# A change to a kernel

A Trainium2 kernel in raw Bass. Each change is traced through the code before it is run; then its result is given, and at the end why.

## The inputs

From the reference program:

~~~python
D_MODEL = 2048
BATCH = 1
SEQ = 512
DEPTH = 2
D_MIX = D_MODEL
N_GROUPS = 4
GROUP_W = D_MIX // N_GROUPS
ROPE_THETA = 500000.0
NORM_EPS = 1e-6
Q_BLOCK = 128
RW_HEAD = 64
RW_HEADS = GROUP_W // RW_HEAD
RW_DECAY_LORA = 32
RW_A_LORA = 32
RW_V_LORA = 32
RW_GN_EPS = 64e-5
RW_COLS = 3 * GROUP_W + RW_DECAY_LORA + RW_A_LORA
ML_HEADS = 4
ML_HEAD = GROUP_W // ML_HEADS
ML_CONV = 4
ML_CHUNK = 64
ML_COLS = 4 * GROUP_W + 2 * ML_HEADS
MLA_HEADS = 4
MLA_V = GROUP_W // MLA_HEADS
MLA_NOPE = 128
MLA_ROPE = 64
MLA_QK = MLA_NOPE + MLA_ROPE
MLA_Q_LORA = 384
MLA_KV_LORA = 256
MLA_COLS = MLA_Q_LORA + MLA_KV_LORA + MLA_ROPE
DA_HEADS = 4
DA_V = GROUP_W // DA_HEADS
DA_QK = DA_V // 2
DA_ROT = DA_QK // 4
DA_COLS = 3 * GROUP_W
IN_WIDTHS = (D_MIX, RW_COLS, ML_COLS, MLA_COLS, DA_COLS)
N_IN = sum(IN_WIDTHS)
kernel_name = 'hybrid_rwkv7_mlstm_mla_diffattn_parallel_heads'
~~~

The reference program's inputs, by name, type and shape:

~~~text
x: float32 [1, 512, 2048]
norm_g: float32 [2, 2048]
w_in: float32 [2, 2048, 7944]
w_out: float32 [2, 2048, 2048]
branch_beta: float32 [2, 4]
rw_mu: float32 [2, 1600]
rw_w0: float32 [2, 512]
rw_w_up: float32 [2, 32, 512]
rw_a0: float32 [2, 512]
rw_a_up: float32 [2, 32, 512]
rw_v0: float32 [1, 512]
rw_v_dn: float32 [1, 512, 32]
rw_v_up: float32 [1, 32, 512]
rw_k_k: float32 [2, 512]
rw_k_a: float32 [2, 512]
rw_r_k: float32 [2, 8, 64]
rw_ln_w: float32 [2, 512]
rw_ln_b: float32 [2, 512]
ml_conv_w: float32 [2, 4, 1024]
ml_conv_b: float32 [2, 1024]
ml_i_b: float32 [2, 4]
ml_f_b: float32 [2, 4]
ml_norm_g: float32 [2, 512]
mla_q_norm_g: float32 [2, 384]
mla_kv_norm_g: float32 [2, 256]
mla_w_q_b: float32 [2, 384, 768]
mla_w_kv_b: float32 [2, 256, 1024]
mla_q_g: float32 [2, 192]
mla_k_g: float32 [2, 192]
da_q_g: float32 [2, 64]
da_k_g: float32 [2, 64]
da_lq1: float32 [2, 64]
da_lk1: float32 [2, 64]
da_lq2: float32 [2, 64]
da_lk2: float32 [2, 64]
da_sub_g: float32 [2, 128]
~~~

## The kernel

This version passes the check below. Parts that the changes do not touch are left out, as marked.

~~~python
from contextlib import ExitStack
import math
import numpy as np
import concourse.bass as bass
from concourse import mybir
BF16 = mybir.dt.bfloat16
F32 = mybir.dt.float32
F32R = mybir.dt.float32r
ALU = mybir.AluOpType
ACT = mybir.ActivationFunctionType
AX = mybir.AxisListType.X
P = 128
D, T, DEPTH = 2048, 512, 2
NT = T // P
KT = D // P
G = 512
EPS = 1e-6
GN_EPS = 64e-5
HEADS = 4
RW_CHUNK = 64
NCH = T // RW_CHUNK
LEVELS = (2, 4, 8, 16, 32)
MASKED = -1e30
VAR_MIN = 1e-36
Z0 = 0
RW0 = D
RW_COLS = 3 * G + 64
# ... lines 28 to 30 left out
N_IN = DA0 + 3 * G
LANE = 32
PIECES = (
# ... lines 34 to 45 left out
NG = len(PIECES)
TOKEN_MAJOR = (G_MLV, G_DAV)
KV1, KPE_LORA, GATES = (4 * G_MISC + j for j in range(3))
STEPS = NG * KT
EARLY_K = 12
OUT_PARTS = ((0, EARLY_K), (EARLY_K, KT))
OUT = [(4 * q + c, c, k, k == k0, k == k1 - 1) for q, (k0, k1) in enumerate(OUT_PARTS) for c in range(4) for k in range(k0, k1)]
TAIL = 4 * (len(OUT_PARTS) - 1)
TAIL_K = KT - EARLY_K
EARLY = sum(q < TAIL for q, *_ in OUT)
ALL_STEPS = STEPS + len(OUT)
HI_FIRST, HI_LAST = 2 * KT, STEPS + EARLY + 4
N_RAW, N_SPLIT = 6, 4
SPLIT_AHEAD = STEPS + EARLY + 2
LOADED_AHEAD = SPLIT_AHEAD + N_RAW
STORE_LATER = KT + N_RAW + N_SPLIT - 3
Y_LOADS = STEPS - KT + 3 + N_RAW + N_SPLIT
def tiles_of(g):
    return 3 if g == G_MISC else 4
ROWS_OF_MEAN = (slice(0, 3), slice(3, 4))
PROJ_TILES = [(n, m) for n in range(STEPS) for m in range(tiles_of(n // KT))]
OUT_TILES = [(n, m) for n in range(STEPS, STEPS + EARLY) for m in range(4)]
FILL = dict(
# ... lines 69 to 76 left out
    da_osq=(3, 4, 3, 3), da_gate=(9, 8, 9, 10))
COLS, _at = {}, 0
for _name, _n in (("rw_mu", 13), ("rw_w0", 4), ("rw_a0", 4), ("rw_v0", 4), ("rw_k_k", 4), ("rw_k_a", 4),
                  ("rw_r_k", 4), ("rw_ln_w", 4), ("rw_ln_b", 4), ("ml_conv_w", 32), ("ml_conv_b", 8),
                  ("ml_norm_g", 4), ("mla_q_norm_g", 3), ("mla_kv_norm_g", 2), ("mla_q_g", 2),
                  ("mla_k_g", 2), ("da_q_g", 1), ("da_k_g", 1), ("da_q_g_swapped", 1), ("da_k_g_swapped", 1), ("da_sub_g", 1), ("norm_g", 16),
                  ("gate_bias", 1), ("lambdas", 4)):
    COLS[_name] = _at
    _at += _n
N_PAR = _at
CONST = {}
_at = 0
for _name, _n in (("ident", P), ("ones", P), ("bones", P), ("eps", 2),
                  ("mask_b", P), ("mask_k", P), ("levels", 5 * 64), ("level1", 64), ("reset", T),
                  ("eye64", 64),
                  ("neg", P), ("rot_mla", 64), ("cos_mla", T), ("sin_mla", T),
                  ("cos_da", T), ("sin_da", T),
                  ("late", T), ("sel_u4", 4)):
    CONST[_name] = (_at, _n)
    _at += _n
N_CONST = _at
ALWAYS = CONST["mask_b"][0]
RW_CONST = (ALWAYS, CONST["neg"][0])
LA_CONST = (CONST["rot_mla"][0], CONST["cos_da"][0])
DA_CONST = (CONST["cos_da"][0], CONST["late"][0])
ML_CONST = (CONST["late"][0], N_CONST)
SWAPPED = np.concatenate([np.arange(8, 16), np.arange(0, 8), np.arange(16, 64)])
def constants():
    c = np.zeros((P, N_CONST), np.float32)
    def put(name, a):
        c[:a.shape[0], CONST[name][0]:CONST[name][0] + a.shape[1]] = a
    r, q = np.arange(P)[:, None], np.arange(P)[None, :]
    put("ident", np.eye(P))
    put("ones", np.ones((P, P)))
    same = r // 64 == q // 64
    put("bones", same * 1.0)
    put("eps", np.tile(np.array([[EPS, GN_EPS]]), (P, 1)))
    s, t = r % 64, np.arange(64)[None, :]
    strict, incl = s < t, s <= t
    put("mask_b", np.concatenate([strict * 1.0, incl * -1.0], 1))
    put("mask_k", np.concatenate([strict * 1.0, incl * 1.0], 1))
    put("levels", np.concatenate([
        (s // (2 * b) == t // (2 * b)) & (s // b % 2 == 1) & (t // b % 2 == 0) for b in LEVELS], 1) * 1.0)
    put("level1", ((t == s + 1) & (s % 2 == 0)) * 1.0)
    put("reset", np.tile((np.arange(T) % RW_CHUNK != 0) * 1.0, (P, 1)))
# ... lines 122 to 124 left out
    def tables(rot):
        inv = theta ** (-np.arange(0, rot, 2, dtype=np.float32) / np.float32(rot))
        ang = np.arange(T, dtype=np.float32)[:, None] * inv[None, :]
        return np.cos(ang).T.astype(np.float32), np.sin(ang).T.astype(np.float32)
# ... lines 129 to 131 left out
    def rotation(n, half, block):
        m = np.zeros((n, n), np.float32)
        for b in range(0, n, block):
            for j in range(half):
                m[b + half + j, b + j] = -1.0
                m[b + j, b + half + j] = 1.0
        return m
# ... lines 139 to 151 left out
def parameters(given):
    table = np.zeros((P, DEPTH, N_PAR + 4), np.float32)
    def put(name, layer, values, at=0):
        first = COLS[name]
        table[at:at + values.shape[1], layer, first:first + values.shape[0]] = values.T
# ... lines 157 to 171 left out
        for at, name in ((0, "ml_i_b"), (32, "ml_f_b")):
# ... lines 173 to 177 left out
LATER_LAYERS = dict(FILL, rw_first=14, rw_lora=(7, *FILL["rw_lora"][1:]))
def planned(counts):
    left, plan = PROJ_TILES + OUT_TILES, {}
    def place(name, h=0, j=0, through=None):
        if through is None:
            n = counts[name][h] if isinstance(counts[name], tuple) else counts[name]
        else:
            n = sum(step < (through + 1) * KT for step, _ in left)
        plan[name, h, j] = left[:n]
        del left[:n]
        assert name[:3] == "da_" or all(step < STEPS for step, _ in plan[name, h, j]), name
# ... lines 189 to 241 left out
PLANS = (planned(FILL), planned(LATER_LAYERS))
def tiles_before(g):
    return 4 * g - (g > G_MISC)
def out_end(q):
    return STEPS + sum(r <= q for r, *_ in OUT)
def z_tile(tile):
    return 4 * (G_Z_RW, G_Z_ML, G_Z_LA, G_Z_DA)[tile // 4] + tile % 4
def build(nc, a, out):
    with ExitStack() as ctx:
        def sb(name, shape, dt=F32):
            return ctx.enter_context(nc.sbuf_tensor(name, shape, dt))
        def sem(name):
            return ctx.enter_context(nc.semaphore(name))
        h_hi = sb("h_hi", [P, KT, T], F32R)
        h_lo = sb("h_lo", [P, KT, T], F32R)
        raw = sb("raw", [P, N_RAW, G])
        w_hi = sb("w_hi", [P, N_SPLIT, G], F32R)
        w_lo = sb("w_lo", [P, N_SPLIT, G], F32R)
        always = sb("always", [P, ALWAYS])
        par_all = sb("par_all", [P, DEPTH, N_PAR + 4])
        par = sb("par", [P, N_PAR + 4])
        mask_ident = sb("mask_ident", [P, P], BF16)[:]
        neg = sb("neg", [P, P], BF16)[:]
        small = sb("small", [P, 80])
        v_first = sb("v_first", [P, 4, T])
        stage = sb("stage", [P, 4, T])
        ARENA = 24528
        arena = sb("arena", [P, ARENA])
        def carve(at, *shape):
            n = int(np.prod(shape))
            assert at + n <= ARENA, (at, n)
            v = arena[:, at:at + n]
            if len(shape) == 2:
                v = v.rearrange("p (a b) -> p a b", a=shape[0])
            if len(shape) == 3:
                v = v.rearrange("p (a b c) -> p a b c", a=shape[0], b=shape[1])
            return v
        class Region:
            def __init__(self, at=0):
                self.at = at
            def __call__(self, *shape):
                v = carve(self.at, *shape)
                self.at += int(np.prod(shape))
                return v
        def const(name, region=None, first=0):
            at, n = CONST[name]
            return (always if region is None else region)[:, at - first:at - first + n]
        ps_proj = ctx.enter_context(nc.psum_tensor("ps_proj", [P, 4, 512], F32))
        ps = ctx.enter_context(nc.psum_tensor("ps", [P, 4, 512], F32))
        p_dram = nc.dram_tensor("projected", (4 * NG, P, T), F32, kind="Internal").ap()
        y_hi_dram = nc.dram_tensor("gated_hi", (EARLY_K, P, T), F32, kind="Internal").ap()
        y_lo_dram = nc.dram_tensor("gated_lo", (EARLY_K, P, T), F32, kind="Internal").ap()
        rows_dram = nc.dram_tensor("gate_rows", (HEADS, 2, T), F32, kind="Internal").ap()
        x_dram = out[0].rearrange("(i p) d -> p i d", p=P)
        ident, ones, bones = const("ident"), const("ones"), const("bones")
        eps_col, gn_eps_col = const("eps")[:, 0:1], const("eps")[:, 1:2]
        x_tok = carve(ARENA - NT * D, NT, D)
        def col(name, j=0):
            return par[:, COLS[name] + j:COLS[name] + j + 1]
        beta = par[:, N_PAR:N_PAR + 4]
        lam4 = par[:, COLS["lambdas"]:COLS["lambdas"] + 4]
# ... lines 303 to 316 left out
        rg = Region()
# ... lines 318 to 330 left out
        rw_bonus = rg(T)
        rw_abv = rg(NT, 2, P)
        rw_bnT, rw_ktT, rw_vT = rg(NT, P), rg(NT, P), rg(NT, P)
        rw_gb, rw_gk = rg(8, P), rg(8, P)
        rw_wup, rw_vup = rg(G), rg(G)
        rw_vdn = rg(4, 32)
        rw_z, rw_yo = rg(T), rg(T)
        rw_wl = rg(NCH)
        rw_vmean = rg(NT, 2)
        ml_early = rg.at
        r2 = Region(reused)
        rw_xt, rw_x, rw_y, rw_pu = r2(8, 64), r2(8, 64), r2(8, 64), r2(8, P)
        assert r2.at <= reused + 3 * T + 5 * T
# ... lines 344 to 354 left out
        rg = Region()
# ... lines 356 to 361 left out
        la_wq, la_wq_pe = rg(3, G), rg(3, 256)
        la_wkv = rg(2, 1024)
        la_rs_at = rg.at
        la_rs = rg(2, T)
        la_rsk, la_rq = carve(la_rs_at, T), carve(la_rs_at + T, NT)
        la_rskq = carve(la_rs_at, T + NT)
        la_peg, la_per, la_pesq = rg(T), rg(T), rg(T)
        la_v = rg(NT, G)
        la_hsq = rg(3, T)
        la_q, la_qp, la_k = rg(T), rg(T), rg(T)
        la_kp, la_tmp = rg(T), rg(T)
        la_pt = rg(NT, T)
        la_z, la_yo, la_e = rg(T), rg(T), rg(T)
        la_mx, la_sum = rg(NT), rg(NT)
        la_qs = rg(T)
        rot_mla = const("rot_mla", la_const, LA_CONST[0])
        cos_mla, sin_mla = const("cos_mla", la_const, LA_CONST[0]), const("sin_mla", la_const, LA_CONST[0])
        rg = Region()
        da_const = rg(DA_CONST[1] - DA_CONST[0])
        cos_da, sin_da = const("cos_da", da_const, DA_CONST[0]), const("sin_da", da_const, DA_CONST[0])
# ... lines 382 to 386 left out
        da_rsk, da_rq = carve(da_rs_at, T), carve(da_rs_at + T, 2 * NT)
        da_p_at = rg.at
        da_p = rg(4, T)
        da_qk = carve(da_p_at, 2, T)
        da_sw = stage[:, 0:2, :]
        da_a = rg(NT, T)
        da_pt = rg(NT, T)
        da_o, da_osq, da_ors = da_rsk, rg(T), rg(T)
        da_z, da_yo, da_e = rg(T), rg(T), rg(T)
        da_mx, da_sum = rg(4), rg(8)
        da_p_first = da_pt[:, 0:2, :].rearrange("p a (b c) -> p (a b) c", b=2)
        x_junk = da_pt[:, 0:2, :].rearrange("p a b -> p (a b)")
        assert rg.at <= ARENA - NT * D, rg.at
        rg = Region()
        above_rw = Region(ml_early)
        ml_const = above_rw(ML_CONST[1] - ML_CONST[0])
        ml_lanes = above_rw(2, T)
        ml_gt, ml_sg = ml_lanes[:, 0, :], ml_lanes[:, 1, :]
        ml_rows = above_rw(2, T)
        ml_in = rg(2, T + 3)
        ml_acc = rg(2, T)
        ml_sil = rg(2, T)
        ml_v = rg(NT, G)
        ml_ucol = rg(NT, 4)
        ml_mn = rg(2, 2, T)
# ... lines 412 to 414 left out
        ml_h, ml_den, ml_sq = rg(T), rg(T), rg(T)
# ... lines 416 to 421 left out
        s_setup, s_masks_ready = sem("setup_loaded"), sem("masks_ready")
# ... lines 423 to 529 left out
        s_ml_rows_stored = sem("ml_rows_stored")
        s_ml_rows_loaded = sem("ml_rows_loaded")
        s_ml_max = sem("ml_max")
        s_ml_w_exp = sem("ml_w_exp")
        s_ml_scores_mm = sem("ml_scores_mm")
        s_ml_s_ready = sem("ml_s_ready")
        s_ml_num_mm = sem("ml_num_mm")
        s_ml_den_mm = sem("ml_den_mm")
        s_ml_h_var = sem("ml_h_var")
        s_ml_squares = sem("ml_squares")
        s_ml_h_sum = sem("ml_h_sum")
        s_ml_h_rs = sem("ml_h_rs")
        s_ml_o_tanh = sem("ml_o_tanh")
        s_da_row_max = sem("da_row_max")
        s_da_scores_mm = sem("da_scores_mm")
# ... lines 545 to 563 left out
        def steps_of_weights():
            for g, pieces in enumerate(PIECES):
                for k in range(KT):
                    yield "w_in", k, pieces
            for _, c, k, *_ in OUT:
                yield "w_out", k, [(c * G, G)]
# ... lines 570 to 575 left out
        for layer in range(DEPTH + 1):
# ... lines 577 to 585 left out
            with nc.Block() as block:
                @block.sync
                def _(sp):
                    def store_group(g):
                        for m in range(tiles_of(g)):
                            rows = 2 * LANE if g == G_MISC and m == 2 else P
                            sp.wait_ge(s_proj_copied, tiles_before(g) + m + 1)
                            sp.dma_start(p_dram[4 * g + m, 0:rows], stage[0:rows, m, :]).then_inc(s_stored[m], 16)
                    if not tail:
                        for i in range(NT):
# ... lines 596 to 642 left out
                def _(pe):
# ... lines 644 to 673 left out
                    def out_product(n, i, bank):
                        _, _, k, first, last_k = OUT[n - STEPS]
                        w1, w2 = w_hi[:, n % N_SPLIT, :], w_lo[:, n % N_SPLIT, :]
                        y1, y2 = h_hi[:, k, i * P:(i + 1) * P], h_lo[:, k, i * P:(i + 1) * P]
                        for j, (lhsT, rhs) in enumerate(((y1, w1), (y1, w2), (y2, w1))):
                            last = mm(bank[:, i, :], lhsT, rhs, start=(first and j == 0),
                                      stop=(last_k and j == 2))
                        if i == 3:
                            last.then_inc(s_split_used, 1)
                        elif last_k:
                            last.then_inc(s_out_done, 1)
                    def out_early(n, i):
                        q, c, k, first, _ = OUT[n - STEPS]
                        if i == 0:
                            pe.wait_ge(s_raw_split, base + n + 1)
                            if c == 0:
                                pe.wait_ge(s_y_loaded[k // 3], 32)
                        if first:
                            if q:
                                pe.wait_ge(s_out_added, tail * 16 + 4 * (q - 1) + i + 1)
                            elif i == 0:
                                pe.wait_ge(s_proj_copied, tiles_before(NG))
                        out_product(n, i, ps_proj)
                    def fill(name, h=0, j=0):
                        for n, m in plan[name, h, j]:
                            (project if n < STEPS else out_early)(n, m)
# ... lines 700 to 711 left out
                                out_product(n, i, (ps, ps_proj)[c % 2])
                    if not body:
                        return
                    if tail:
                        pe.wait_ge(s_out_added, 12)
                    else:
                        pe.wait_ge(s_setup, 16)
                    for i in range(NT):
                        if not tail:
                            pe.wait_ge(s_x_loaded[i], 16)
                        for k in range(4):
                            last = turn(ps[:, k, i * P:(i + 1) * P], x_tok[:, i, k * P:(k + 1) * P], ident)
                            if i == NT - 1:
                                last.then_inc(s_x_turned, 1)
                    for n, tiles in enumerate(ROWS_OF_MEAN):
                        pe.wait_ge(s_rs_diag, n + 1)
                        mm(ps_proj[:, n, tiles.start * P:tiles.stop * P], ones, rs_diag[:, tiles, :],
                           start=True, stop=True).then_inc(s_rs_mm, 1)
                    pe.wait_ge(s_rs_ready, 2)
                    for k in range(4, KT):
                        pe.wait_ge(s_h_scaled, k - 3)
# ... lines 733 to 774 left out
                    for h in range(HEADS):
# ... lines 776 to 809 left out
                        for i in range(NT):
                            qs = slice(i * P, (i + 1) * P)
                            mm(ps[:, i, qs], mask_ident, neg, start=False, stop=True).then_inc(s_scores_mm, 1)
                        fill("la_probs", h)
                        pe.wait_ge(s_probs_ready, h + 1)
# ... lines 815 to 829 left out
                    for hp in range(4):
# ... lines 831 to 970 left out
                        pe.wait_ge(s_rw_state_ready, (NCH - 2) * (hp + 1))
                        mm(ps[:, 0, :], bones, rw_sq, start=True, stop=True).then_inc(s_rw_bonus_sum, 1)
                        for c in range(1, NCH):
                            fed = slice(256 + c // 2 * 64, 256 + c // 2 * 64 + 64)
# ... lines 975 to 981 left out
                        pe.wait_ge(s_rw_y_squared, hp + 1)
                        mm(ps[:, 1, :], bones, rw_kk, start=True, stop=True).then_inc(s_rw_var, 1)
                        if hp == 0:
                            fill("to_z_rw")
# ... lines 986 to 996 left out
                    for h in range(HEADS):
# ... lines 998 to 1013 left out
                        last.then_inc(s_ml_num_mm, 1)
                        if h == 0:
                            fill("to_z_ml")
                        fill("ml_h", h)
                        pe.wait_ge(s_ml_s_ready, 2 * h + 2)
                        mm(ps[:, 1, :], ones, ml_sum, start=True, stop=True).then_inc(s_ml_den_mm, 1)
                        pe.wait_ge(s_ml_squares, 2 * h + 1)
                        mm(ps[:, 2, :], ones, ml_sq, start=True, stop=True).then_inc(s_ml_h_sum, 1)
                        fill("ml_gate", h)
                        fill("ml_rest", h)
                    fill("to_dak")
                    fill("to_z_da")
                    pe.wait_ge(s_y_ready, 12)
                    fill("da_first")
                    for h in range(HEADS):
# ... lines 1029 to 1057 left out
                        pe.wait_ge(s_da_osq_ready, h + 1)
                        mm(ps[:, 1, :], ones, da_osq, start=True, stop=True).then_inc(s_da_osum_mm, 1)
                        fill("da_gate", h)
                    fill("rest")
                @block.scalar
                def _(act):
                    counts = [0]
                    def link(ins):
                        counts[0] += 1
                        ins.then_inc(s_act_order, 1)
                        act.wait_ge(s_act_order, counts[0])
                    def evacuate(g, m):
                        if m < tiles_of(g) - 1:
                            act.wait_ge(s_proj_done, tiles_before(g) - g + m + 1)
                        else:
                            act.wait_ge(s_split_used, base + KT * (g + 1))
                        if g == G_DAV:
                            nc.scalar.activation(da_v[:, m, :], ps_proj[:, m, :], ACT.Copy).then_inc(s_proj_copied, 1)
                            return
                        if g:
                            act.wait_ge(s_stored[m], 16 * (g - (m == 3 and g > G_MISC)))
                        rows = 2 * LANE if g == G_MISC and m == 2 else P
                        nc.scalar.activation(stage[0:rows, m, :], ps_proj[0:rows, m, :], ACT.Copy).then_inc(s_proj_copied, 1)
                    def high_part(at_all):
                        act.wait_ge(s_raw_loaded[at_all % N_RAW], raw_target[at_all])
                        if at_all >= N_SPLIT:
                            act.wait_ge(s_split_used, at_all - N_SPLIT + 1)
                        width = widths[at_all]
                        nc.scalar.activation(w_hi[:, at_all % N_SPLIT, 0:width], raw[:, at_all % N_RAW, 0:width], ACT.Copy
                                             ).then_inc(s_hi_by_act, 1)
                    def fill(name, h=0, j=0):
                        for n, m in plan[name, h, j]:
                            if n < STEPS and n % KT == KT - 1:
                                evacuate(n // KT, m)
                            if m == tiles_of(n // KT if n < STEPS else 0) - 1 and n + N_SPLIT < HI_FIRST:
                                high_part(base + n + N_SPLIT)
                    def wait_stored(g):
                        for m in range(4):
                            act.wait_ge(s_stored[m], 16 * (g + 1 - (m == 3 and g >= G_MISC)))
                    def load_z(tile, z):
                        act.dma_start(z, p_dram[z_tile(tile)]).then_inc(s_z_loaded, 16)
                    def tanh_z(n, z, e):
                        act.wait_ge(s_z_loaded, 16 * (n + 1))
                        if n % 4 and n < EARLY_K:
                            act.wait_ge(s_y_kept, 32 * n)
                        nc.scalar.activation(e, z, ACT.Tanh, scale=0.5).then_inc(s_z_tanh, 1)
                    def keep_y(n, tile, yo, z, e):
                        act.wait_ge(s_y_ready, n + 1)
                        if n % 4 < 3:
                            load_z(tile + 1, z)
                        if 8 <= n < 12:
                            nc.scalar.activation(e.bitcast(F32R), yo, ACT.Copy).then_inc(s_y_high, 1)
                        act.wait_ge(s_y_halves, n + 1)
                        act.dma_start(y_hi_dram[tile], e).then_inc(s_y_kept, 16)
                        act.dma_start(y_lo_dram[tile], yo).then_inc(s_y_kept, 16)
                    def load_ln():
                        link(nc.scalar.activation(table_set, eps_col, ACT.Ln))
                    def rstd(dst, src, n, eps):
                        link(nc.scalar.activation(dst, src, ACT.Ln, scale=1.0 / n, bias=eps))
                        return nc.scalar.activation(dst, dst, ACT.Exp, scale=-0.5)
# ... lines 1118 to 1122 left out
                    def square_x(i, c, n):
                        squares[0] += 1
                        nc.scalar.activation(x_junk[:, 0:n], x_tok[:, i, c * n:(c + 1) * n], ACT.Square,
                                             accum_out=ms_parts[:, i, c:c + 1]).then_inc(s_x_squared, 1)
                        act.wait_ge(s_x_squared, squares[0])
                    def root_of_mean(n, tiles):
                        act.wait_ge(s_x_squares, n + 1)
                        nc.scalar.activation(rs_x[:, tiles], ms[:, tiles], ACT.Sqrt, scale=1.0 / D, bias=EPS).then_inc(s_x_mean, 1)
                    def copy_mean(n, tiles):
                        cols = slice(tiles.start * P, tiles.stop * P)
                        act.wait_ge(s_rs_mm, n + 1)
                        nc.scalar.activation(rs_b[:, cols], ps_proj[:, n, cols], ACT.Copy).then_inc(s_rs_ready, 1)
                    def keep_x(c, tiles=slice(0, NT)):
                        act.wait_ge(s_out_added, 4 * c + tiles.stop)
                        act.dma_start(x_dram[:, tiles, c * G:(c + 1) * G], x_tok[:, tiles, c * G:(c + 1) * G]
                                      ).then_inc(s_out_kept, 16)
# ... lines 1139 to 1211 left out
                    def copy_turned(n, pt, name):
                        act.wait_ge(s_probs_turned, n + 1)
                        for j in range(NT):
                            nc.scalar.activation(pt[:, j, j * P:T], ps[:, j, j * P:T], ACT.Copy).then_inc(s_probs_t_copied, 1)
                        fill(name, n % HEADS)
# ... lines 1217 to 1274 left out
                    link(nc.scalar.activation(ml_rows[0:HEADS, 1, :], ml_rows[0:HEADS, 1, :], ACT.Square, scale=EPS ** 0.5))
                    act.dma_start(rows_dram, ml_rows[0:HEADS]).then_inc(s_ml_rows_stored, 16)
                    fill("rw_first")
                    for hp in range(4):
# ... lines 1279 to 1340 left out
                        act.wait_ge(s_rw_carried, hp + 1)
                        nc.scalar.activation(rw_kk.rearrange("p (i c t) -> p c i t", i=NT, c=2), y_parts, ACT.Square).then_inc(s_rw_y_squared, 1)
                        fill("rw_carried", hp)
                        load_ln()
                        act.wait_ge(s_rw_var, hp + 1)
                        rstd(rw_nr, ps[:, 1, :], 64, GN_EPS).then_inc(s_rw_rstd, 1)
                        if hp == 0:
                            fill("to_z_rw")
                            wait_stored(G_Z_RW)
                            load_z(0, rw_z)
                        tanh_z(4 + hp, rw_z, rw_e)
                        fill("rw_gate", hp)
                    keep_y(7, 3, rw_yo, rw_z, rw_e)
                    act.wait_ge(s_y_kept, 32 * 8)
                    fill("to_mlo")
                    wait_stored(G_MLO)
                    act.wait_ge(s_ml_cleared, 1)
                    act.dma_start(ml_v, p_dram[4 * G_MLV:4 * G_MLV + 4].rearrange("j p t -> p j t")).then_inc(s_ml_first_loaded, 16)
                    def load_ml_qk(h):
                        act.dma_start(ml_in[:, 0, 3:T + 3], p_dram[4 * G_MLQ + h]).then_inc(s_ml_qk_loaded, 16)
                        act.dma_start(ml_in[:, 1, 3:T + 3], p_dram[4 * G_MLK + h]).then_inc(s_ml_qk_loaded, 16)
                    def load_ml_rows(h):
                        act.dma_start(ml_mn[:, h % 2], rows_dram[h].partition_broadcast(P)).then_inc(s_ml_rows_loaded, 16)
                    def load_ml_o(h):
                        act.dma_start(ml_o, p_dram[4 * G_MLO + h]).then_inc(s_ml_o_loaded, 16)
                    def gate_of_convolution(h):
                        act.wait_ge(s_ml_conv, h + 1)
                        if h < HEADS - 1:
                            load_ml_qk(h + 1)
                        nc.scalar.activation(ml_sil, ml_acc, ACT.Tanh, scale=0.5).then_inc(s_ml_conv_tanh, 1)
                    load_ml_qk(0)
                    act.wait_ge(s_ml_rows_stored, 16)
                    load_ml_rows(0)
                    load_ml_o(0)
                    for h in range(HEADS):
# ... lines 1376 to 1393 left out
                            fill("to_z_ml")
                            wait_stored(G_Z_ML)
                            load_z(4, ml_z)
                            tanh_z(8, ml_z, ml_e)
                        act.wait_ge(s_ml_num_mm, h + 1)
                        nc.scalar.activation(ml_sq, ps[:, 0, :], ACT.Square).then_inc(s_ml_squares, 1)
                        fill("ml_h", h)
                        act.wait_ge(s_ml_den_mm, h + 1)
                        nc.scalar.activation(ml_den, ps[:, 1, :], ACT.Square, scale=EPS ** 0.5).then_inc(s_ml_squares, 1)
                        fill("ml_gate", h)
                        load_ln()
                        act.wait_ge(s_ml_h_var, h + 1)
                        link(nc.scalar.activation(ml_rs, ml_den, ACT.Ln, bias=VAR_MIN))
                        nc.scalar.activation(ml_rs, ml_rs, ACT.Exp, scale=-0.5).then_inc(s_ml_h_rs, 1)
                        if h < HEADS - 1:
                            gate_of_convolution(h + 1)
                        fill("ml_rest", h)
                        keep_y(8 + h, 4 + h, ml_yo, ml_z, ml_e)
                    act.wait_ge(s_y_kept, 32 * 12)
                    def load_da_qk(h):
                        act.dma_start(da_in[:, 0, :], p_dram[4 * G_DAQ + h]).then_inc(s_da_loaded, 16)
                        act.dma_start(da_in[:, 1, :], p_dram[4 * G_DAK + h]).then_inc(s_da_loaded, 16)
                    def load_da_swapped(h):
                        for b in (0, 64):
                            for to, of in ((b, b + 8), (b + 8, b)):
                                act.dma_start(da_sw[to:to + 8], p_dram[4 * G_DAQ + h:4 * G_DAK + h + 1:4, of:of + 8].rearrange("s p t -> p s t")
                                              ).then_inc(s_da_swapped, 16)
                    def square_qk(h):
                        act.wait_ge(s_da_loaded, 32 * (h + 1))
                        link(nc.scalar.activation(da_sq, da_in, ACT.Square))
                        link(nc.scalar.activation(da_g[:, 0, :], da_in[:, 0, :], ACT.Copy, scale=col("da_q_g")))
                        nc.scalar.activation(da_g[:, 1, :], da_in[:, 1, :], ACT.Copy, scale=col("da_k_g")).then_inc(s_da_squared, 1)
                        if h < HEADS - 1:
                            act.wait_ge(s_da_squared, h + 1)
                            load_da_qk(h + 1)
                    fill("to_dak")
                    wait_stored(G_DAK)
                    load_da_qk(0)
                    act.dma_start(da_const, a["const"][:, DA_CONST[0]:DA_CONST[1]]).then_inc(s_da_first_loaded, 16)
                    fill("to_z_da")
                    square_qk(0)
# ... lines 1435 to 1439 left out
                    for h in range(HEADS):
# ... lines 1441 to 1464 left out
                        act.wait_ge(s_pv_done, HEADS + h + 1)
                        nc.scalar.activation(da_osq, ps[:, 0, :], ACT.Square).then_inc(s_da_osq_ready, 1)
                        act.wait_ge(s_da_osum_mm, h + 1)
                        rstd(da_ors, ps[:, 1, :], P, EPS).then_inc(s_da_ors_ready, 1)
                        act.wait_ge(s_y_ready, 12 + h + 1)
                        if h < HEADS - 1:
                            load_z(12 + h + 1, da_z)
                @block.vector
                def _(dve):
                    counts = [0]
                    v = nc.vector
                    def link(ins):
                        counts[0] += 1
                        ins.then_inc(s_dve_order, 1)
                        dve.wait_ge(s_dve_order, counts[0])
                    MUL, ADD, SUB, MAX, MIN = ALU.mult, ALU.add, ALU.subtract, ALU.max, ALU.min
                    def gate(n, j, z, e, yo, y):
# ... lines 1482 to 1490 left out
                        if n < 8:
                            link(v.tensor_copy(e.bitcast(F32R), yo))
                            v.tensor_tensor(yo.bitcast(F32R), yo, e, SUB).then_inc(s_y_halves, 1)
                    def low_half(n, e, yo):
                        dve.wait_ge(s_y_high, n - 7)
                        v.tensor_tensor(yo.bitcast(F32R), yo, e, SUB).then_inc(s_y_halves, 1)
                    def add_tile(q, i, bank):
                        if i < 3:
                            dve.wait_ge(s_out_done, (3 * (q - TAIL) if q >= TAIL else 12 * tail + 3 * q) + i + 1)
                        else:
                            dve.wait_ge(s_split_used, (tail_base if q >= TAIL else base) + out_end(q))
                        part = x_tok[:, i, (q % 4) * G:(q % 4 + 1) * G]
                        v.tensor_tensor(part, part, bank[:, i, :], ADD).then_inc(s_out_added, 1)
                    if not tail:
                        dve.wait_ge(s_setup, 16)
                        v.tensor_copy(mask_ident, ident).then_inc(s_masks_ready, 1)
                        dve.wait_ge(s_params_loaded, 32)
                        v.tensor_copy(neg, neg_f32).then_inc(s_masks_ready, 1)
                        dve.wait_ge(s_masks_ready, 2)
                    if body:
                        dve.wait_ge(s_params_loaded, 32)
                        v.tensor_copy(par[:], par_all[:, layer, :]).then_inc(s_par_ready, 1)
                        dve.wait_ge(s_par_ready, 1)
                        v.tensor_tensor(lam_prod[0:64, :], lam4[0:64, 0:4:2], lam4[0:64, 1:4:2], MUL).then_inc(s_lam_ready, 1)
                        for dst, name in ((half_w0, "rw_w0"), (half_a0, "rw_a0"), (half_v0, "rw_v0"),
# ... lines 1516 to 1521 left out
                    def inverse_root(n, tiles):
                        n_tiles = tiles.stop - tiles.start
                        dve.wait_ge(s_x_squared, 12 + tiles.stop if tail else 2 * tiles.stop)
                        v.tensor_reduce(ms[:, tiles], ms_parts[:, tiles, 0:pieces_of_x], AX, ADD).then_inc(s_x_squares, 1)
                        dve.wait_ge(s_x_mean, n + 1)
                        link(v.reciprocal(rs_x[:, tiles], rs_x[:, tiles]))
                        v.tensor_tensor(rs_diag[:, tiles, :], ident[:, None, :].to_broadcast([P, n_tiles, P]), rs_x[:, tiles, None].to_broadcast([P, n_tiles, P]), MUL).then_inc(s_rs_diag, 1)
                    if tail:
                        for c in range(3):
# ... lines 1531 to 1540 left out
                    def scale_h(k):
                        dve.wait_ge(s_x_turned, k + 1)
                        if k >= 4:
                            dve.wait_ge(s_h_split, k - 3)
                        v.scalar_tensor_tensor(out=h_whole[:, k % 4, :], in0=ps[:, k % 4, :], scalar=col("norm_g", k), in1=rs_b, op0=MUL, op1=MUL).then_inc(s_h_scaled, 1)
                    dve.wait_ge(s_rs_ready, 2)
                    scale_h(0)
                    for k in range(KT):
                        if k + 1 < KT:
                            scale_h(k + 1)
                        dve.wait_ge(s_h_hi_ready, k + 1)
                        v.tensor_tensor(h_lo[:, k, :], h_whole[:, k % 4, :], h_hi[:, k, :].bitcast(F32), SUB).then_inc(s_h_split, 1)
                    dve.wait_ge(s_la_loaded, 16 * 12)
                    link(v.tensor_tensor(la_sq, la_in, la_in, MUL))
                    v.tensor_scalar(la_peg, la_pe, col("mla_k_g", 1), None, MUL).then_inc(s_la_squared, 1)
                    link(v.scalar_tensor_tensor(out=la_pesq, in0=la_pe, scalar=0.5, in1=la_pe, op0=MUL, op1=MUL))
                    dve.wait_ge(s_la_rs_ready, 1)
# ... lines 1558 to 1561 left out
                    link(v.tensor_tensor(la_per, la_peg, cos_mla, MUL))
                    v.tensor_tensor(la_per, la_per, la_tmp, ADD).then_inc(s_la_scaled, 1)
                    dve.wait_ge(s_da_lam_exp, 1)
                    link(v.tensor_tensor(neg_lam, lam2[:, 1:2], lam2[:, 0:1], SUB))
                    link(v.tensor_scalar(neg_lam, neg_lam, -lam_init, None, ADD))
                    def row_maxima(mx, banks, scales):
                        for b, i in banks:
                            link(v.tensor_reduce(mx[:, b:b + 1], ps[:, b, 0:(i + 1) * P], AX, MAX))
                        return v.scalar_tensor_tensor(out=mx, in0=mx, scalar=-1.0, in1=scales, op0=MUL, op1=MUL)
                    for h in range(HEADS):
                        own = slice(64 * (h % 2), 64 * (h % 2) + 64)
                        dve.wait_ge(s_la_head_squared, 2 * h + 1)
                        v.tensor_tensor(la_hsq[:, 2, :], la_hsq[:, 2, :], la_pesq, ADD).then_inc(s_la_squared, 1)
                        dve.wait_ge(s_la_head_squared, 2 * h + 2)
                        v.tensor_tensor(la_hsq[own, 0, :], la_hsq[own, 0, :], la_hsq[own, 1, :], ADD).then_inc(s_la_squared, 1)
# ... lines 1577 to 1598 left out
                    def shift(x, mu, rows_=slice(0, P)):
                        link(v.tensor_tensor(rw_d[rows_, :], x[rows_, 0:T], x[rows_, 1:T + 1], SUB))
                        return v.scalar_tensor_tensor(out=x[rows_, 1:T + 1], in0=rw_d[rows_, :],
                                                      scalar=mu[rows_, :], in1=x[rows_, 1:T + 1], op0=MUL, op1=ADD)
# ... lines 1603 to 1631 left out
                    for hp in range(4):
# ... lines 1633 to 1674 left out
                        for f, (dst, mask) in enumerate(((rw_gb, mask_b), (rw_gk, mask_k))):
# ... lines 1676 to 1682 left out
                            if f == 0:
                                link(v.tensor_tensor(rw_xt, rw_gb[:, :, 0:64], level1[:, None, :].to_broadcast([P, 8, 64]), MUL))
                                v.tensor_tensor(rw_xt, eye64[:, None, :].to_broadcast([P, 8, 64]), rw_xt, SUB).then_inc(s_rw_xt_first, 1)
                        n_levels = len(LEVELS)
                        for lv in range(n_levels):
# ... lines 1688 to 1691 left out
                            if lv < n_levels - 1:
                                dve.wait_ge(s_rw_x_mm, (n_levels - 1) * hp + lv + 1)
                                x = rw_x.rearrange("p (h i) c -> p h (i c)", h=2)
                                v.tensor_tensor(x, x, ps[:, 0:2, 256:512], SUB).then_inc(s_rw_x_stepped, 1)
                        dve.wait_ge(s_rw_xt_mm, n_levels * (hp + 1))
                        xt = rw_xt.rearrange("p (h i) c -> p h (i c)", h=2)
                        v.tensor_tensor(xt, xt, ps[:, 2:4, 0:256], SUB).then_inc(s_rw_xt_stepped, 1)
                        dve.wait_ge(s_rw_pu_mm, hp + 1)
                        v.tensor_copy(rw_pu[:, 4:8, :], ps[:, 1, :].rearrange("p (i c) -> p i c", i=NT)).then_inc(s_rw_pu_ready, 1)
# ... lines 1701 to 1732 left out
                    def convolve(h):
                        dve.wait_ge(s_ml_qk_loaded, 32 * (h + 1))
                        for s, n in ((0, h), (1, 4 + h)):
                            link(v.tensor_scalar(ml_acc[:, s, :], ml_in[:, s, 3:T + 3], col("ml_conv_w", 24 + n), col("ml_conv_b", n), MUL, ADD))
                            for tap in (2, 1, 0):
                                ins = v.scalar_tensor_tensor(out=ml_acc[:, s, :], in0=ml_in[:, s, tap:tap + T], scalar=col("ml_conv_w", 8 * tap + n), in1=ml_acc[:, s, :], op0=MUL, op1=ADD)
                                if s and not tap:
                                    ins.then_inc(s_ml_conv, 1)
                                else:
                                    link(ins)
                    convolve(0)
                    for h in range(HEADS):
# ... lines 1745 to 1763 left out
                                link(ins)
                        dve.wait_ge(s_ml_s_ready, 2 * h + 1)
                        link(v.tensor_copy(ml_sum[:, 0:P], ml_s[:, 0, 0:P]))
                        link(v.tensor_tensor(ml_sum[:, P:T], ml_s[:, 0, P:T], ml_s[:, 1, P:T], ADD))
                        link(v.tensor_tensor(ml_sum[:, 2 * P:T], ml_sum[:, 2 * P:T], ml_s[:, 2, 2 * P:T], ADD))
                        v.tensor_tensor(ml_sum[:, 3 * P:T], ml_sum[:, 3 * P:T], ml_s[:, 3, 3 * P:T], ADD).then_inc(s_ml_s_ready, 1)
                        if h < HEADS - 1:
                            convolve(h + 1)
                        dve.wait_ge(s_ml_squares, 2 * h + 2)
                        link(v.tensor_tensor(ml_den, ml_den, ml_nf, MAX))
                        dve.wait_ge(s_ml_h_sum, h + 1)
                        v.scalar_tensor_tensor(out=ml_den, in0=ps[:, 2, :], scalar=1.0 / P, in1=ml_den, op0=MUL, op1=ADD).then_inc(s_ml_h_var, 1)
                        dve.wait_ge(s_ml_o_tanh, h + 1)
                        dve.wait_ge(s_ml_h_rs, h + 1)
                        link(v.scalar_tensor_tensor(out=ml_h, in0=ps[:, 0, :], scalar=half_ml_g[:, h:h + 1], in1=ml_rs, op0=MUL, op1=MUL))
                        link(v.scalar_tensor_tensor(out=ml_h, in0=ml_oe, scalar=1.0, in1=ml_h, op0=ADD, op1=MUL))
                        gate(8 + h, 1, ml_z, ml_e, ml_yo, ml_h)
                    low_half(11, ml_e, ml_yo)
                    def split_y(k, y):
                        link(v.tensor_copy(h_hi[:, k, :], y))
                        v.tensor_tensor(h_lo[:, k, :], y, h_hi[:, k, :].bitcast(F32), SUB).then_inc(s_y_split, 1)
                    def fill(name, h=0, j=0):
                        for n, i in plan[name, h, j]:
                            if n >= STEPS:
                                q, _, _, _, last_k = OUT[n - STEPS]
                                if last_k:
                                    if q == 0 and i == 0:
                                        dve.wait_ge(s_x_prefetched, 16)
                                    add_tile(q, i, ps_proj)
# ... lines 1793 to 1796 left out
                    for h in range(HEADS):
# ... lines 1798 to 1803 left out
                        dve.wait_ge(s_da_rs_ready, h + 1)
                        v.tensor_tensor(da_g[:, 1, :], da_g[:, 1, :], da_rsk, MUL).then_inc(s_da_qk_ready, 1)
                        fill("da_sums", h)
                        for f in range(2):
# ... lines 1808 to 1837 left out
_INS = ["x", "w_in", "w_out", "rw_w_up", "rw_a_up", "rw_v_dn", "rw_v_up", "mla_w_q_b", "mla_w_kv_b"]
_OUT = ((1, T, D), "float32")
def kernel(**inputs):
# ... lines 1841 to 1847 left out
    for name, a in given.items():
        arrays[f"in_{name}_dram"] = a
        args[name] = nc.dram_tensor(f"in_{name}_dram", a.shape, mybir.dt.from_np(a.dtype), kind="ExternalInput").ap()
    out = nc.dram_tensor("out_0_dram", _OUT[0], mybir.dt.from_np(np.dtype(_OUT[1])), kind="ExternalOutput").ap()
# ... lines 1852 to 1855 left out
~~~

## The check

Each version is built for the chip and then run in the instruction-level simulator with its race detector on. The run must end, and the outputs must be finite and agree with the reference within bounds. A version can fail by a data race, a semaphore race, a deadlock, NaN or inf, wrong values, a read of memory that it has not written, or a refusal by the build. The simulator fills memory that was never written with NaN and refuses most reads of bytes that still belong to an earlier tile.

## Change 1, to the kernel above

~~~diff
--- before.py
+++ after.py
@@ -86,7 +86,7 @@
 N_PAR = _at
 CONST = {}
 _at = 0
-for _name, _n in (("ident", P), ("ones", P), ("bones", P), ("eps", 2),
+for _name, _n in (("ident", P), ("eps", 2),
                   ("mask_b", P), ("mask_k", P), ("levels", 5 * 64), ("level1", 64), ("reset", T),
                   ("eye64", 64),
                   ("neg", P), ("rot_mla", 64), ("cos_mla", T), ("sin_mla", T),
@@ -107,9 +107,6 @@
         c[:a.shape[0], CONST[name][0]:CONST[name][0] + a.shape[1]] = a
     r, q = np.arange(P)[:, None], np.arange(P)[None, :]
     put("ident", np.eye(P))
-    put("ones", np.ones((P, P)))
-    same = r // 64 == q // 64
-    put("bones", same * 1.0)
     put("eps", np.tile(np.array([[EPS, GN_EPS]]), (P, 1)))
     s, t = r % 64, np.arange(64)[None, :]
     strict, incl = s < t, s <= t
@@ -258,6 +255,9 @@
         w_hi = sb("w_hi", [P, N_SPLIT, G], F32R)
         w_lo = sb("w_lo", [P, N_SPLIT, G], F32R)
         always = sb("always", [P, ALWAYS])
+        of_ones = sb("of_ones", [P, 2, P], F32R)[:]
+        halves_of_sq = sb("halves_of_sq", [P, 2, T], F32R)
+        sq_hi, sq_lo = halves_of_sq[:, 0, :], halves_of_sq[:, 1, :]
         par_all = sb("par_all", [P, DEPTH, N_PAR + 4])
         par = sb("par", [P, N_PAR + 4])
         mask_ident = sb("mask_ident", [P, P], BF16)[:]
@@ -265,7 +265,7 @@
         small = sb("small", [P, 80])
         v_first = sb("v_first", [P, 4, T])
         stage = sb("stage", [P, 4, T])
-        ARENA = 24528
+        ARENA = 23504
         arena = sb("arena", [P, ARENA])
         def carve(at, *shape):
             n = int(np.prod(shape))
@@ -293,7 +293,9 @@
         y_lo_dram = nc.dram_tensor("gated_lo", (EARLY_K, P, T), F32, kind="Internal").ap()
         rows_dram = nc.dram_tensor("gate_rows", (HEADS, 2, T), F32, kind="Internal").ap()
         x_dram = out[0].rearrange("(i p) d -> p i d", p=P)
-        ident, ones, bones = const("ident"), const("ones"), const("bones")
+        ident = const("ident")
+        ones_r, bones_r = of_ones[:, 0, :], of_ones[:, 1, :]
+        ones, bones = ones_r.bitcast(F32), bones_r.bitcast(F32)
         eps_col, gn_eps_col = const("eps")[:, 0:1], const("eps")[:, 1:2]
         x_tok = carve(ARENA - NT * D, NT, D)
         def col(name, j=0):
@@ -334,6 +336,7 @@
         rw_gb, rw_gk = rg(8, P), rg(8, P)
         rw_wup, rw_vup = rg(G), rg(G)
         rw_vdn = rg(4, 32)
+        ml_rows_at = rg.at
         rw_z, rw_yo = rg(T), rg(T)
         rw_wl = rg(NCH)
         rw_vmean = rg(NT, 2)
@@ -365,13 +368,14 @@
         la_rs = rg(2, T)
         la_rsk, la_rq = carve(la_rs_at, T), carve(la_rs_at + T, NT)
         la_rskq = carve(la_rs_at, T + NT)
-        la_peg, la_per, la_pesq = rg(T), rg(T), rg(T)
+        la_per, la_pesq = rg(T), rg(T)
         la_v = rg(NT, G)
         la_hsq = rg(3, T)
         la_q, la_qp, la_k = rg(T), rg(T), rg(T)
         la_kp, la_tmp = rg(T), rg(T)
         la_pt = rg(NT, T)
         la_z, la_yo, la_e = rg(T), rg(T), rg(T)
+        la_peg = la_e
         la_mx, la_sum = rg(NT), rg(NT)
         la_qs = rg(T)
         rot_mla = const("rot_mla", la_const, LA_CONST[0])
@@ -391,7 +395,8 @@
         da_sw = stage[:, 0:2, :]
         da_a = rg(NT, T)
         da_pt = rg(NT, T)
-        da_o, da_osq, da_ors = da_rsk, rg(T), rg(T)
+        da_o, da_osq = da_rsk, rg(T)
+        da_ors = da_osq
         da_z, da_yo, da_e = rg(T), rg(T), rg(T)
         da_mx, da_sum = rg(4), rg(8)
         da_p_first = da_pt[:, 0:2, :].rearrange("p a (b c) -> p (a b) c", b=2)
@@ -402,7 +407,7 @@
         ml_const = above_rw(ML_CONST[1] - ML_CONST[0])
         ml_lanes = above_rw(2, T)
         ml_gt, ml_sg = ml_lanes[:, 0, :], ml_lanes[:, 1, :]
-        ml_rows = above_rw(2, T)
+        ml_rows = carve(ml_rows_at, 2, T)
         ml_in = rg(2, T + 3)
         ml_acc = rg(2, T)
         ml_sil = rg(2, T)
@@ -535,7 +540,7 @@
         s_ml_s_ready = sem("ml_s_ready")
         s_ml_num_mm = sem("ml_num_mm")
         s_ml_den_mm = sem("ml_den_mm")
-        s_ml_h_var = sem("ml_h_var")
+        s_ml_low_and_var = sem("ml_low_and_var")
         s_ml_squares = sem("ml_squares")
         s_ml_h_sum = sem("ml_h_sum")
         s_ml_h_rs = sem("ml_h_rs")
@@ -723,6 +728,7 @@
                             last = turn(ps[:, k, i * P:(i + 1) * P], x_tok[:, i, k * P:(k + 1) * P], ident)
                             if i == NT - 1:
                                 last.then_inc(s_x_turned, 1)
+                    pe.wait_ge(s_masks_ready, 3)
                     for n, tiles in enumerate(ROWS_OF_MEAN):
                         pe.wait_ge(s_rs_diag, n + 1)
                         mm(ps_proj[:, n, tiles.start * P:tiles.stop * P], ones, rs_diag[:, tiles, :],
@@ -1017,8 +1023,10 @@
                         fill("ml_h", h)
                         pe.wait_ge(s_ml_s_ready, 2 * h + 2)
                         mm(ps[:, 1, :], ones, ml_sum, start=True, stop=True).then_inc(s_ml_den_mm, 1)
-                        pe.wait_ge(s_ml_squares, 2 * h + 1)
-                        mm(ps[:, 2, :], ones, ml_sq, start=True, stop=True).then_inc(s_ml_h_sum, 1)
+                        pe.wait_ge(s_ml_squares, 3 * h + 2)
+                        mm(ps[:, 2, :], ones_r, sq_hi, start=True, stop=False)
+                        pe.wait_ge(s_ml_low_and_var, 2 * h + 1)
+                        mm(ps[:, 2, :], ones_r, sq_lo, start=False, stop=True).then_inc(s_ml_h_sum, 1)
                         fill("ml_gate", h)
                         fill("ml_rest", h)
                     fill("to_dak")
@@ -1347,6 +1355,7 @@
                         if hp == 0:
                             fill("to_z_rw")
                             wait_stored(G_Z_RW)
+                            act.wait_ge(s_ml_rows_stored, 16)
                             load_z(0, rw_z)
                         tanh_z(4 + hp, rw_z, rw_e)
                         fill("rw_gate", hp)
@@ -1397,12 +1406,13 @@
                             tanh_z(8, ml_z, ml_e)
                         act.wait_ge(s_ml_num_mm, h + 1)
                         nc.scalar.activation(ml_sq, ps[:, 0, :], ACT.Square).then_inc(s_ml_squares, 1)
+                        nc.scalar.activation(sq_hi, ps[:, 0, :], ACT.Square).then_inc(s_ml_squares, 1)
                         fill("ml_h", h)
                         act.wait_ge(s_ml_den_mm, h + 1)
                         nc.scalar.activation(ml_den, ps[:, 1, :], ACT.Square, scale=EPS ** 0.5).then_inc(s_ml_squares, 1)
                         fill("ml_gate", h)
                         load_ln()
-                        act.wait_ge(s_ml_h_var, h + 1)
+                        act.wait_ge(s_ml_low_and_var, 2 * h + 2)
                         link(nc.scalar.activation(ml_rs, ml_den, ACT.Ln, bias=VAR_MIN))
                         nc.scalar.activation(ml_rs, ml_rs, ACT.Exp, scale=-0.5).then_inc(s_ml_h_rs, 1)
                         if h < HEADS - 1:
@@ -1502,11 +1512,16 @@
                         part = x_tok[:, i, (q % 4) * G:(q % 4 + 1) * G]
                         v.tensor_tensor(part, part, bank[:, i, :], ADD).then_inc(s_out_added, 1)
                     if not tail:
+                        ones_first = stage[:, 0:2, 0:P]
+                        link(v.memset(ones_first, 1.0))
+                        link(v.memset(ones_first[0:64, 1, 64:P], 0.0))
+                        link(v.memset(ones_first[64:P, 1, 0:64], 0.0))
+                        v.tensor_copy(of_ones, ones_first).then_inc(s_masks_ready, 1)
                         dve.wait_ge(s_setup, 16)
                         v.tensor_copy(mask_ident, ident).then_inc(s_masks_ready, 1)
                         dve.wait_ge(s_params_loaded, 32)
                         v.tensor_copy(neg, neg_f32).then_inc(s_masks_ready, 1)
-                        dve.wait_ge(s_masks_ready, 2)
+                        dve.wait_ge(s_masks_ready, 3)
                     if body:
                         dve.wait_ge(s_params_loaded, 32)
                         v.tensor_copy(par[:], par_all[:, layer, :]).then_inc(s_par_ready, 1)
@@ -1767,12 +1782,14 @@
                         link(v.tensor_tensor(ml_sum[:, P:T], ml_s[:, 0, P:T], ml_s[:, 1, P:T], ADD))
                         link(v.tensor_tensor(ml_sum[:, 2 * P:T], ml_sum[:, 2 * P:T], ml_s[:, 2, 2 * P:T], ADD))
                         v.tensor_tensor(ml_sum[:, 3 * P:T], ml_sum[:, 3 * P:T], ml_s[:, 3, 3 * P:T], ADD).then_inc(s_ml_s_ready, 1)
+                        dve.wait_ge(s_ml_squares, 3 * h + 2)
+                        v.tensor_tensor(sq_lo, ml_sq, sq_hi.bitcast(F32), SUB).then_inc(s_ml_low_and_var, 1)
                         if h < HEADS - 1:
                             convolve(h + 1)
-                        dve.wait_ge(s_ml_squares, 2 * h + 2)
+                        dve.wait_ge(s_ml_squares, 3 * h + 3)
                         link(v.tensor_tensor(ml_den, ml_den, ml_nf, MAX))
                         dve.wait_ge(s_ml_h_sum, h + 1)
-                        v.scalar_tensor_tensor(out=ml_den, in0=ps[:, 2, :], scalar=1.0 / P, in1=ml_den, op0=MUL, op1=ADD).then_inc(s_ml_h_var, 1)
+                        v.scalar_tensor_tensor(out=ml_den, in0=ps[:, 2, :], scalar=1.0 / P, in1=ml_den, op0=MUL, op1=ADD).then_inc(s_ml_low_and_var, 1)
                         dve.wait_ge(s_ml_o_tanh, h + 1)
                         dve.wait_ge(s_ml_h_rs, h + 1)
                         link(v.scalar_tensor_tensor(out=ml_h, in0=ps[:, 0, :], scalar=half_ml_g[:, h:h + 1], in1=ml_rs, op0=MUL, op1=MUL))
~~~

### Trace

1. The diff, in order.
- `CONST` and `constants()` lose "ones" and "bones", so `ALWAYS` and later offsets drop by 256 columns.
- New SBUF: `of_ones` [P,2,P] F32R and `halves_of_sq` [P,2,T] F32R, viewed as `sq_hi`, `sq_lo`.
- `ARENA` goes from 24528 to 23504.
- `ones` and `bones` become F32 bitcasts of `of_ones`.
- Aliases: `ml_rows` over `rw_z`/`rw_yo`, `la_peg` = `la_e`, `da_ors` = `da_osq`.
- `s_ml_h_var` becomes `s_ml_low_and_var`.
- PE: a wait for `s_masks_ready` 3, and the ML square sum as two F32R matmuls into `ps[:, 2, :]`.
- ACT: a wait for `s_ml_rows_stored`, an added Square into `sq_hi`, a new wait value.
- DVE: memsets in `stage`, a copy to `of_ones`, the subtraction into `sq_lo`, new wait values.

2. Space, in fp32 columns per partition. `always` loses 256, `of_ones` adds 256, `halves_of_sq` adds 1024 and the arena loses 1024. The net is 0, so the SBUF total is as in the passing version.

3. Arena asserts. `x_tok` moves from 16336 to 15312. Does `assert rg.at <= ARENA - NT * D` for the DA region still hold? The bound drops by 1024 and the region by 512 (`da_ors`). Printed terms: `da_const` 1024, `da_p`, `da_a`, `da_pt` 2048 each, `da_osq` 512, z/yo/e 1536, `da_mx`/`da_sum` 12, in all 9228. That leaves 6084 for lines 382 to 386, which declare the inputs, `da_g`, `da_v` and the area at `da_rs_at`. Three pairs of 2T and a `da_v` of 2048 would make 5120, leaving 964: a T + 2*NT area (520) fits and a 2T area does not. Those lines are left out, so this remains a residual risk.

4. The ML area above RW took 516 + 1024 + 1024 = 2564 and now takes 1540. It shrinks by exactly the 1024 that the arena loses, so its `carve` assert holds as before. LA saves 512 against 1024; its total is partly unseen.

5. Who writes the ones, and before which read? DVE fills `ones_first` = `stage[:, 0:2, 0:P]` with 1.0, then zeroes rows 0:64 columns 64:128 and rows 64:128 columns 0:64 of plane 1. That is the block diagonal of the deleted `same`. Each memset is under `link`, so the same-engine write-to-read hazard that the Trainium skill's VectorE page warns of is met by a semaphore. The copy to F32R keeps 0 and 1 exact, and it increments `s_masks_ready`. PE waits for 3 ahead of the first `mm(... ones, rs_diag ...)`, and every later `mm` on `ones` or `bones` is behind that wait on the same queue.

6. The count of `s_masks_ready`: copy, `mask_ident` and `neg`, all from DVE, make 3. DVE's own wait is raised to 3. Could an unseen PE wait for 2 pass before `neg`? PE has already passed 3 by the time it reaches the scores. In later layers the value stays at 3 if the semaphore persists, as the `if not tail` increments require. No cycle: DVE needs only `s_setup` and `s_params_loaded`, both DMA.

7. `stage` as scratch. ACT's `evacuate` overwrites it only after `s_proj_done` or `s_split_used`, produced by PE after its wait for 3, which includes the copy that read `stage`. Ordered.

8. `ml_rows` over `rw_z`, `rw_yo`. The last printed use of `ml_rows` is `act.dma_start(rows_dram, ml_rows[0:HEADS])`. First printed write of `rw_z`: `load_z(0, rw_z)` at hp = 0, now behind `act.wait_ge(s_ml_rows_stored, 16)`. `rw_yo` is written in `gate`, which reads the tanh of that z and so comes later. ML's `load_ml_rows` reads DRAM, not `ml_rows`. Before that, does `ml_rows` at its lower address meet live LA data? `ml_lanes`, which feed it, also lie in arena space shared with LA, and the ordering lines are left out; nothing printed contradicts it.

9. `la_peg` = `la_e`. DVE writes `la_peg` after `s_la_loaded` and last reads it, as printed, in `v.tensor_tensor(la_per, la_peg, cos_mla, MUL)`, ahead of `s_la_scaled`. `la_e` is written by the Tanh of the gate of head 0. That should follow score work needing `la_per`; the ACT lines are left out. The bytes may also lie inside `x_tok`. DVE has by then waited for all 16 `s_x_turned`, so PE's reads of `x_tok` are over. Whether `keep_x` DMAs have ended rests on left-out lines.

10. `da_ors` = `da_osq`. ACT writes the square, PE reads it and increments `s_da_osum_mm`, ACT waits for h + 1 and only then runs `rstd` into the same bytes. The next head's Square follows `act.wait_ge(s_y_ready, 12 + h + 1)`, after DVE's use. Closed.

11. ML counts. ACT increments `s_ml_squares` by `ml_sq`, `sq_hi`, `ml_den`: 1, 2, 3 for h = 0; 4, 5, 6 for h = 1; 10, 11, 12 for h = 3. PE and DVE wait for 3h + 2 (2, 5, 11), DVE for 3h + 3 (3, 6, 12). DVE alone increments `s_ml_low_and_var`: 1, 2, and 7, 8 at h = 3; PE waits 2h + 1, ACT 2h + 2. Here each semaphore's increments are all on compute instructions of a single engine and leave no ambiguous wait.

12. Can these wait in a circle? DVE gives `s_ml_s_ready` 2h + 2, then waits for the squares. These need `s_ml_num_mm`, which PE increments before its wait for 2h + 2. PE runs the denominator, the high half, then waits for `sq_lo`, which DVE makes without PE. ACT's `ml_den` needs only the denominator. `convolve(h + 1)` follows, before ACT waits for it. No circle.

13. Reuse at h + 1. ACT rewrites `ml_sq` and `sq_hi` after its wait for 2h + 2, so DVE has read both; `s_ml_num_mm` h + 2 comes after PE's matmul on `sq_hi`, and matmuls complete in program order. DVE rewrites `sq_lo` after having waited for `s_ml_h_sum` h + 1. ACT reads bank 0 while PE writes bank 1 or `ps_proj`, with no collision.

14. Legality and values. Both matmul operands are F32R, like `w_hi` with `h_hi`; `start=True, stop=False` then `start=False, stop=True` into bank 2, nothing between. The Trainium skill's PSUM page gives this as overwrite, then add. High plus residual restores the square closely.

15. Weighing. No fault is found in the printed lines. The riskiest new access is `rw_z` landing on `ml_rows`, closed by `act.wait_ge(s_ml_rows_stored, 16)`. The remaining doubt is the DA assert and the unseen order around `la_e`. The forecast is a pass.

Verdict before the run: it passes the check (chance of passing: 77 in 100).

### Result

The version passed the check.

## Why change 1 passed

A near version failed with a semaphore race:

~~~text
SemaphoreRace: Activation (I-8855) waits for semaphore $100 setup_loaded >= 16, which can be met by Activation (I-8846) (incremented it to 16) and also by DVE (I-9975) (incremented it to 32): on hardware the wait may pass after either.
~~~

From that version to this one:

~~~diff
--- before.py
+++ after.py
@@ -721,5 +721,5 @@
                         pe.wait_ge(s_out_added, 12)
                     else:
-                        pe.wait_ge(s_setup, 32)
+                        pe.wait_ge(s_setup, 16)
                     for i in range(NT):
                         if not tail:
@@ -729,4 +729,5 @@
                             if i == NT - 1:
                                 last.then_inc(s_x_turned, 1)
+                    pe.wait_ge(s_masks_ready, 3)
                     for n, tiles in enumerate(ROWS_OF_MEAN):
                         pe.wait_ge(s_rs_diag, n + 1)
@@ -1516,10 +1517,10 @@
                         link(v.memset(ones_first[0:64, 1, 64:P], 0.0))
                         link(v.memset(ones_first[64:P, 1, 0:64], 0.0))
-                        v.tensor_copy(of_ones, ones_first).then_inc(s_setup, 16)
-                        dve.wait_ge(s_setup, 32)
+                        v.tensor_copy(of_ones, ones_first).then_inc(s_masks_ready, 1)
+                        dve.wait_ge(s_setup, 16)
                         v.tensor_copy(mask_ident, ident).then_inc(s_masks_ready, 1)
                         dve.wait_ge(s_params_loaded, 32)
                         v.tensor_copy(neg, neg_f32).then_inc(s_masks_ready, 1)
-                        dve.wait_ge(s_masks_ready, 2)
+                        dve.wait_ge(s_masks_ready, 3)
                     if body:
                         dve.wait_ge(s_params_loaded, 32)
~~~

The change most easily breaks where the new producer of the ones announces itself. `of_ones` is now written by DVE, while `always` seems to arrive by DMA under `s_setup`, in a line left out, and no printed line orders the two.

In this version the copy ends in `.then_inc(s_masks_ready, 1)`. The three printed increments of that semaphore (the copies into `of_ones`, `mask_ident` and `neg`) all come from DVE in one stream. PE reaches its first read of `ones` only after `pe.wait_ge(s_masks_ready, 3)`, so every `mm` on `ones` or `bones` follows the copy. No printed line increments `s_setup` any more (the increment that the message gives to Activation is in a line left out), and PE and DVE wait for 16.

The near version instead had `v.tensor_copy(of_ones, ones_first).then_inc(s_setup, 16)`. Its PE and DVE waited for 32, which needs both increments. But Activation waits for `setup_loaded >= 16`, in a line left out, and the message says that I-8846 or DVE's I-9975 can meet it. I-9975 is likely that copy. The wait could then pass on DVE's increment before that of I-8846, which likely marks the landing of the constants.

The rule comes from the message: a wait must not be one that either of two unordered increments can meet. The matmul pair on `sq_hi` and `sq_lo` holds by its own counts.

On a chip. No chip run of this version is shown, and a pass in the simulator leaves that open.

The trace in hindsight. The forecast was right. Steps 5 and 6 decided it: the copy counts on `s_masks_ready`, DVE makes all three increments, and PE waits for 3 before reading `ones`. The recount agrees: 9228 printed columns in the DA region with 6084 left, 1540 above RW, squares waits 2, 5, 11, and `s_ml_low_and_var` at 7 and 8 for h = 3.

Step 15 named `rw_z` over `ml_rows` as the riskiest access. The near run failed elsewhere, at a shared count, and the trace did not ask what an Activation wait on `s_setup` would see. Steps 3, 4, 8 and 9 rested partly on left-out lines. The pass settles the DA assert, and in the simulator the order around `la_e` and `ml_rows`.

To carry over. When data loaded by DMA is replaced by data that an engine writes, count the new producer on a semaphore whose increments come in one order or whose waits count them all, and check every engine's wait on the old semaphore before adding a second incrementer to it.
